# Two-layer hybrid network: recurrent and attention mixers, MLA, Fourier mixing, FFN

A Trainium2 kernel in Tile, and a series of changes to it. Each change is traced through the code, then its result is given.

The kernel keeps the activations as eight [128, 512] tiles with features on partitions and runs mixer, attention, Fourier and feed-forward stages over them. Each weight slab is loaded by DMA and split into a high and a low F32R part, and `mm3` sums three matmuls into a PSUM bank. The recurrent mixers build 64-token chunk matrices, and `core` inverts the within-chunk system with three passes, forms a transition and an input term per chunk, and carries the state through eight chunks. Tiles come from tagged pools (`BUFS` for the SBUF pool `fp`, two banks for each of four PSUM tags), and `stream` sets the tag and the priority of the work inside it. Semaphores are generated from the tracked reads and writes of each tile, and a tile waits for a slot of its tag until an earlier holder is released.

## The inputs

The reference program's inputs, by name, type and shape:

~~~text
x: float32 [1, 512, 1024]
ffn_norm: float32 [2, 2, 1024]
ffn_w_gate: float32 [2, 2, 1024, 2816]
ffn_w_up: float32 [2, 2, 1024, 2816]
ffn_w_down: float32 [2, 2, 2816, 1024]
mix_norm: float32 [2, 1024]
w_in: float32 [2, 1024, 3280]
w_out: float32 [2, 1024, 1024]
att_q_norm: float32 [2, 64]
att_k_norm: float32 [2, 64]
rwkv_mu: float32 [2, 896]
rwkv_w0: float32 [2, 256]
rwkv_w_up: float32 [2, 32, 256]
rwkv_a0: float32 [2, 256]
rwkv_a_up: float32 [2, 32, 256]
rwkv_g_up: float32 [2, 64, 256]
rwkv_k_k: float32 [2, 256]
rwkv_k_a: float32 [2, 256]
rwkv_r_k: float32 [2, 4, 64]
rwkv_gn_w: float32 [2, 256]
rwkv_gn_b: float32 [2, 256]
rwkv_v0: float32 [1, 256]
rwkv_v_down: float32 [1, 256, 32]
rwkv_v_up: float32 [1, 32, 256]
gdn_conv: float32 [2, 4, 768]
gdn_a_log: float32 [2, 4]
gdn_dt_bias: float32 [2, 4]
gdn_o_norm: float32 [2, 64]
c_2: float32 [1, 1024]
ctx_2: float32 [1, 256, 1024]
c_ctx_2: float32 [1024]
ada_w_2: float32 [2, 1024, 6144]
ada_b_2: float32 [2, 6144]
norm1_g_2: float32 [2, 1024]
norm2_g_2: float32 [2, 1024]
w_in_2: float32 [1, 1024, 2208]
q_norm_g_2: float32 [1, 384]
kv_norm_g_2: float32 [1, 256]
w_uq_2: float32 [1, 384, 768]
w_ukv_2: float32 [1, 256, 1024]
q_gain_2: float32 [1, 96]
k_gain_2: float32 [1, 96]
conv_w_2: float32 [1, 3, 512]
w_o_2: float32 [1, 1024, 1024]
w_fourier_2: float32 [1, 1024, 1024]
ffn_w1_2: float32 [2, 1024, 2816]
ffn_w3_2: float32 [2, 1024, 2816]
ffn_w2_2: float32 [2, 2816, 1024]
~~~

## The kernel

This version passes the check below. Parts that the changes do not touch are left out, as marked.

~~~python
from contextlib import ExitStack, contextmanager
import math
import numpy as np
import concourse.bass as bass
import concourse.tile as tile
from concourse import mybir
from concourse._compat import with_exitstack
F32 = mybir.dt.float32
F32R = mybir.dt.float32r
I32 = mybir.dt.int32
BF16 = mybir.dt.bfloat16
AF = mybir.ActivationFunctionType
ALU = mybir.AluOpType
AX = mybir.AxisListType
D = 1024
T = 512
F = 2816
KD = D // 128
NF = F // 128
SL = 1024
EPS = 1e-6
UH = T // 2 + 2
DEC = math.exp(-0.5)
BIG = 1e30
SEL = -3e38
BUFS = {"xs": 16, "x": 8, "w": 4, "c": 17, "a": 17, "g": 12}
BANKS = {"pj": 2, "c": 2, "a": 2, "x": 2}
def _const_table():
# ... lines 29 to 41 left out
    a2 = np.concatenate([np.tile((p2 // 64).astype(f)[:, None] * inv2, 2), np.tile((p2 % 64).astype(f)[:, None] * inv2, 2)], 1).astype(f)
    sg2 = np.tile(np.repeat([-1.0, 1.0], 8), 2).astype(f)
# ... lines 44 to 53 left out
_CT = _const_table()
_CO = {}
# ... lines 56 to 59 left out
_CN = _o
_PF = [("ffn_norm0", 8), ("ffn_norm1", 8), ("mix_norm", 8), ("mu", 7), ("w0", 2), ("a0", 2), ("k_k", 2), ("k_a", 2),
       ("r_k", 2), ("gn_w", 2), ("gn_b", 2), ("v0", 2), ("conv", 24), ("o_norm", 1),
       ("q_norm", 64), ("k_norm", 64), ("a_log", 4), ("dt_bias", 4)]
_PO = {}
# ... lines 65 to 68 left out
_PN = _o
_QF = [("norm1_g0", 8), ("norm1_g1", 8), ("norm2_g0", 8), ("norm2_g1", 8), ("ada_b0", 48), ("ada_b1", 48),
       ("q_norm_g", 3), ("kv_norm_g", 2), ("conv_w", 12), ("q_gain", 96), ("k_gain", 96), ("q0", 1)]
_QO = {}
# ... lines 73 to 76 left out
_QN = _o
def bc(ap, shape):
    return ap.to_broadcast(shape)
class Net:
    def __init__(self, ctx, tc, cst):
        self.ctx, self.tc, self.nc = ctx, tc, tc.nc
        nc = self.nc
        self.xp = ctx.enter_context(tc.tile_pool(name="xp", bufs=1))
        self.sm = ctx.enter_context(tc.tile_pool(name="sm", bufs=2))
        self.fp = ctx.enter_context(tc.tile_pool(name="fp", bufs=1))
        self.wraw = ctx.enter_context(tc.tile_pool(name="wraw", bufs=3))
        self.whi = ctx.enter_context(tc.tile_pool(name="whi", bufs=2))
        self.wlo = ctx.enter_context(tc.tile_pool(name="wlo", bufs=2))
        self.ps = ctx.enter_context(tc.tile_pool(name="ps", bufs=1, space=bass.MemoryType.PSUM))
        self.dr = ctx.enter_context(tc.tile_pool(name="dr", bufs=1, space=bass.MemoryType.DRAM))
        self.cst = self.xp.tile([128, _CN], F32, name="cst")
        self.reset = self.xp.tile([128, T], BF16, name="reset")
# ... lines 94 to 100 left out
    def phase(self):
        self.base += 400000
        self.next = {}
        self.tc.cur_priority = self.base
    @contextmanager
    def stream(self, tag, level):
        old, pri = self.tag, self.tc.cur_priority
        key = (tag, level)
        self.tag, self.tc.cur_priority = tag, self.next.get(key, self.base + int(level * 40000))
        yield
        self.next[key] = self.tc.cur_priority
        self.tag, self.tc.cur_priority = old, pri
    def c(self, name):
        o, n = _CO[name]
        return self.cst[:, o:o + n]
    def f(self, name="f", dt=F32, tag=None):
        tag = tag or self.tag
        return self.fp.tile([128, T], dt, tag=tag, name=name, bufs=BUFS[tag])
    def bank(self, name="bank", tag=None):
        tag = tag or {"w": "pj", "g": "x"}.get(self.tag, self.tag)
        return self.ps.tile([128, 512], F32, tag=tag, name=name, bufs=BANKS[tag])
    def s(self, shape, name, bufs=2):
        return self.sm.tile(shape, F32, tag=f"{self.tag}_{name}", name=name, bufs=bufs)
    def slab(self, src, k, n):
        nc = self.nc
        raw = self.wraw.tile([128, SL], F32, tag="wraw", name="wraw")
        hi = self.whi.tile([128, SL], F32R, tag="whi", name="whi")
        lo = self.wlo.tile([128, SL], F32R, tag="wlo", name="wlo")
        nc.sync.dma_start(out=raw[:, :k * n].rearrange("p (k n) -> p k n", k=k), in_=src)
        nc.scalar.copy(out=hi[:, :k * n], in_=raw[:, :k * n])
        nc.vector.tensor_sub(out=lo[:, :k * n], in0=raw[:, :k * n], in1=hi[:, :k * n].bitcast(F32))
        v = lambda t: t[:, :k * n].rearrange("p (k n) -> p k n", k=k)
        return v(hi), v(lo)
    def mm3(self, out, wh, wl, xh, xl, start, stop):
        mm = self.nc.tensor.matmul
        mm(out, lhsT=wh, rhs=xh, start=start, stop=False)
        mm(out, lhsT=wh, rhs=xl, start=False, stop=False)
        mm(out, lhsT=wl, rhs=xh, start=False, stop=stop)
    def split(self, src, hi, lo):
        self.nc.scalar.copy(out=hi, in_=src)
        self.nc.vector.tensor_sub(out=lo, in0=src, in1=hi.bitcast(F32))
    def rsqrt(self, src, n, eps):
        nc = self.nc
        v, y, t = self.s([128, n], f"rsv{n}"), self.s([128, n], f"rsy{n}"), self.s([128, n], f"rst{n}")
# ... lines 145 to 155 left out
        return y
    def rsqrt3(self, src, n, eps):
        nc = self.nc
        v, y, t = self.s([128, n], f"rsv{n}"), self.s([128, n], f"rsy{n}"), self.s([128, n], f"rst{n}")
        nc.vector.tensor_scalar(out=v, in0=src, scalar1=eps, scalar2=None, op0=ALU.add)
        nc.vector.tensor_scalar(out=y.bitcast(I32), in0=v.bitcast(I32), scalar1=-0.5, scalar2=float(0x5f3759df),
                                op0=ALU.mult, op1=ALU.add)
        for _ in range(3):
            nc.vector.tensor_mul(out=t, in0=y, in1=y)
            nc.vector.scalar_tensor_tensor(out=t, in0=t, scalar=-0.5, in1=v, op0=ALU.mult, op1=ALU.mult)
            nc.vector.scalar_tensor_tensor(out=y, in0=t, scalar=1.5, in1=y, op0=ALU.add, op1=ALU.mult)
        return y
# ... lines 168 to 181 left out
    def rms(self, acc, ones, nt, eps, tag=None, copy=True):
# ... lines 183 to 197 left out
        r = self.xp.tile([128, T], F32, tag="rstd", name="rstd", bufs=1)
        nc.vector.tensor_copy(out=r[:, :nt * 128], in_=b[:, :nt * 128])
        return rc, r
    def sumsq(self, xs, w=T):
        nc = self.nc
        acc = None
        for i, x in enumerate(xs):
            sq = self.f("sq")
            nc.scalar.activation(out=sq[:, :w], in_=x, func=AF.Square)
            if i + 1 == len(xs):
                return [acc, sq]
            if acc is not None:
                nc.vector.tensor_add(out=sq[:, :w], in0=acc[:, :w], in1=sq[:, :w])
            acc = sq
# ... lines 212 to 276 left out
class Mix:
    def __init__(self, net, l, x, par, w_in, lup, v_down, v_up, w_out, vfirst):
# ... lines 279 to 283 left out
        xd = n.dr.tile([128, KD, T], F32, name=f"xd{l}")
        for k in range(KD):
            nc.sync.dma_start(out=xd[:, k], in_=x[k])
        self.lp = net.xp.tile([128, 256], F32, tag="lp", name="lp")
# ... lines 288 to 293 left out
        def go(part, tag="c", level=0):
            with n.stream(tag, level):
                next(part, None)
# ... lines 297 to 340 left out
    def p(self, name, j=None):
        o, n = _PO[name]
        return self.par[:, o:o + n] if j is None else self.par[:, o + j:o + j + 1]
    def proj_fm(self, c0, n=128):
        with self.n.stream("w", 2):
            wh, wl = self.n.slab(self.w_in[:, c0:c0 + n].rearrange("(k p) n -> p k n", p=128), KD, n)
            b = self.n.bank("pf")
            for k in range(KD):
                self.n.mm3(b[:n], wh[:, k], wl[:, k], self.xh[k], self.xl[k], k == 0, k == KD - 1)
            P = self.n.f("pz")
            self.nc.vector.tensor_mul(out=P[:n], in0=b[:n], in1=self.r[:n])
        return P
    def proj_tm(self, c0, evac, tiles=range(4)):
        with self.n.stream("w", 2):
# ... lines 355 to 368 left out
            for j, t in enumerate(tiles):
                evac(t, bs[j // 2][:, (j % 2) * 256:(j % 2 + 1) * 256])
    def tr(self, out, in_):
        self.nc.tensor.transpose(out, in_, self.n.c("ident")[:in_.shape[0], :in_.shape[0]])
    def misc(self):
        nc, n = self.nc, self.n
        t = self.proj_fm(0, 80)
        b = n.bank("mxt")
        for i in range(4):
            self.tr(b[:, i * 80:(i + 1) * 80], t[:80, i * 128:(i + 1) * 128])
        self.xt = n.xp.tile([128, 4, 80], F32, tag="xt", name="xt")
        nc.scalar.copy(out=self.xt, in_=b[:, :320].rearrange("p (t c) -> p t c", t=4))
    def rope_tables(self, g):
        nc = self.nc
        cd = self.n.c("cosd").rearrange("p (t c) -> p t c", t=4)
        sd = self.n.c("sind").rearrange("p (t c) -> p t c", t=4)
        ab = self.n.f("ropet").rearrange("p (a t c) -> p a t c", a=2, t=4)
        a, b = ab[:, 0], ab[:, 1]
        g3 = g.rearrange("p (o c) -> p o c", o=1)
        nc.gpsimd.tensor_mul(out=a, in0=cd, in1=bc(g3, [128, 4, 64]))
        for h in range(2):
            o, s = slice(h * 32, h * 32 + 32), slice(32 - h * 32, 64 - h * 32)
            nc.gpsimd.tensor_mul(out=b[:, :, o], in0=sd[:, :, o], in1=bc(g3[:, :, s], [128, 4, 32]))
        return a, b
    def rope(self, x, a, b, nh, out):
        nc = self.nc
        x3 = x.rearrange("p (h c) -> p h c", h=nh)
        u3 = self.n.f("rpu", tag="x")[:, :nh * 64].rearrange("p (h c) -> p h c", h=nh)
        w = lambda m: bc(m.rearrange("p (o c) -> p o c", o=1), [128, nh, m.shape[1]])
        for h in range(2):
            o, s = slice(h * 32, h * 32 + 32), slice(32 - h * 32, 64 - h * 32)
            nc.vector.tensor_mul(out=u3[:, :, o], in0=x3[:, :, s], in1=w(b[:, o]))
        nc.gpsimd.tensor_mul(out=out, in0=x3, in1=w(a))
        nc.vector.tensor_add(out=out, in0=out, in1=u3)
# ... lines 403 to 415 left out
    def proj_q(self, c0, tiles=range(4)):
        qs = {t: self.n.f("qtm") for t in tiles}
        for s in range(2):
            self.proj_tm(c0 + s * 256, lambda t, b: self.nc.scalar.activation(
                out=qs[t][:, s * 256:(s + 1) * 256], in_=b, func=AF.Copy, scale=self.rc[:, t:t + 1]), tiles)
        return qs
    def index_in(self):
        nc, n = self.nc, self.n
        sm = self.sm
        cd = n.c("cosd").rearrange("p (t c) -> p t c", t=4)
        sd = n.c("sind").rearrange("p (t c) -> p t c", t=4)
        ki2 = n.f("ki2").rearrange("p (t a c) -> p t a c", t=4, a=2)
        for t in range(4):
            self.rope(self.xt[:, t, 0:64], cd[:, t], sd[:, t], 1, ki2[:, t, 0:1, :])
            nc.gpsimd.tensor_copy(out=ki2[:, t, 1, :], in_=ki2[:, t, 0, :])
        b = n.bank("kiT")
        for t in range(4):
            self.tr(b[:, t * 128:(t + 1) * 128], ki2[:, t].rearrange("p a c -> p (a c)"))
        self.kih, self.kil = n.f("kih", F32R), n.f("kil", F32R)
        n.split(b, self.kih, self.kil)
# ... lines 436 to 442 left out
        mk = n.xp.tile([128, 1152], BF16, tag="px", name="msk")
        self.msk = [n.c("cm"), mk[:, 0:256], mk[:, 256:640], mk[:, 640:1152]]
    def index(self, t):
# ... lines 446 to 449 left out
        acc = n.f("acc")
        nc.gpsimd.memset(acc[:, :w - 128], 0.0)
        nc.gpsimd.tensor_copy(out=acc[:, w - 128:w], in_=n.c("cm"))
        for h in range(8):
            b = n.bank("lg")
            nc.tensor.matmul(b[:, :w], lhsT=q[h], rhs=self.kih[:, :w], start=True, stop=False)
            nc.tensor.matmul(b[:, :w], lhsT=q[h], rhs=self.kil[:, :w], start=False, stop=True)
            nc.scalar.activation(out=b[:, :w], in_=b[:, :w], func=AF.Relu, scale=self.wabs[:, t, h:h + 1])
            nc.vector.scalar_tensor_tensor(out=acc[:, :w], in0=b[:, :w], scalar=self.wsgn[:, t, h:h + 1],
# ... lines 459 to 465 left out
    def att_in(self):
        nc, n, sm = self.nc, self.n, self.sm
        kk, sq = n.f("kk"), n.f("ksq")
        self.v = n.f("v").rearrange("p (t c) -> p t c", t=4)
        def evac(t, b):
            nc.scalar.activation(out=kk[:, t * 128:(t + 1) * 128], in_=b[:, 0:128], func=AF.Copy, scale=self.rc[:, t:t + 1])
            nc.scalar.activation(out=self.v[:, t], in_=b[:, 128:256], func=AF.Copy, scale=self.rc[:, t:t + 1])
        self.proj_tm(592, evac)
        yield
# ... lines 475 to 480 left out
        for t in range(4):
# ... lines 482 to 484 left out
            nc.vector.tensor_mul(out=kr[:, :, 1, :], in0=kr[:, :, 0, :], in1=s)
            nc.gpsimd.tensor_copy(out=kr[:, :, 0, :], in_=kr[:, :, 1, :])
            for g in range(2):
                self.tr(b[g][:, t * 128:(t + 1) * 128], kr[:, g].rearrange("p a c -> p (a c)"))
        self.kh = [n.f(f"kh{g}", F32R) for g in range(2)]
        self.kl = [n.f(f"kl{g}", F32R) for g in range(2)]
# ... lines 491 to 503 left out
    def att_out(self):
        n = self.n
        for i in range(4):
            self.yh[i], self.yl[i] = n.f(f"yh{i}", F32R, "xs"), n.f(f"yl{i}", F32R, "xs")
            for t in range(4):
                ts = slice(t * 128, (t + 1) * 128)
                n.split(self.o[t][:, i * 128:(i + 1) * 128], self.yh[i][:, ts], self.yl[i][:, ts])
    def att(self, t, sb, pb):
        nc, n, sm = self.nc, self.n, self.sm
        self.rope(self.q[t], self.qab[0][:, t], self.qab[1][:, t], 8, self.q[t].rearrange("p (h c) -> p h c", h=8))
        qs = self.stack_q(self.q[t])
        w = (t + 1) * 128
        mx, nb, se, ri = [n.s([128, 8], f"sx{j}") for j in range(4)]
        o = n.bank("o", "x")
        qsc = self.qsc
        for g in range(2):
            p = [n.f("p", tag="x") for _ in range(4)]
            for r in range(4):
                h = g * 4 + r
                b = n.bank("s", sb)
                nc.tensor.matmul(b[:, :w], lhsT=qs[h], rhs=self.kh[g][:, :w], start=True, stop=False)
                nc.tensor.matmul(b[:, :w], lhsT=qs[h], rhs=self.kl[g][:, :w], start=False, stop=True)
                nc.vector.tensor_tensor_reduce(out=p[r][:, :w], in0=b[:, :w], in1=self.msk[t], scale=1.0, scalar=-3e38,
                                               op0=ALU.add, op1=ALU.max, accum_out=mx[:, h:h + 1])
                c = slice(t * 8 + h, t * 8 + h + 1)
                hs = slice(h, h + 1)
                nc.vector.scalar_tensor_tensor(out=nb[:, hs], in0=mx[:, hs], scalar=-1.0, in1=qsc[:, c], op0=ALU.mult, op1=ALU.mult)
                nc.scalar.activation(out=p[r][:, :w], in_=p[r][:, :w], func=AF.Exp, bias=nb[:, hs],
                                     scale=qsc[:, c], accum_out=se[:, hs])
                nc.vector.reciprocal(out=ri[:, hs], in_=se[:, hs])
                nc.scalar.activation(out=p[r][:, :w], in_=p[r][:, :w], func=AF.Copy, scale=ri[:, hs])
            for s in range(t + 1):
                b = n.bank("pT", pb)
                for r in range(4):
                    self.tr(b[:, r * 128:(r + 1) * 128], p[r][:, s * 128:(s + 1) * 128])
                pT = n.f("pT", tag="x")
                (nc.scalar.copy if s % 2 else nc.vector.tensor_copy)(out=pT, in_=b)
                for e in range(2):
                    nc.tensor.matmul(o[e * 64:(e + 1) * 64, g * 256:(g + 1) * 256],
                                     lhsT=self.v[:, s, g * 64:g * 64 + 64],
                                     rhs=pT.rearrange("p (a e q) -> p a e q", a=2, e=2)[:, :, e, :],
                                     start=(s == 0 and g == 0), stop=(s == t and g == 1))
        self.o.append(n.f("oe"))
        nc.scalar.copy(out=self.o[t], in_=o)
    def half(self, name):
        return [self.n.f(name).rearrange("p (i c) -> p i c", i=4) for _ in range(2)]
    def core(self, G, R, KH, RT, PC, extra=None, beta=None):
        nc, n, sm = self.nc, self.n, self.sm
        n.uid += 1
        s1 = n.dr.tile([64, 2064], F32, name=f"s1_{n.uid}")
        s2 = n.dr.tile([2, 64, 256], F32, name=f"s2_{n.uid}")
# ... lines 555 to 563 left out
        X = x16[:, 0].rearrange("p (r c) -> p r c", r=16)
        nc.gpsimd.memset(x16[:, 0], 0.0)
        nc.gpsimd.memset(x16[:, 0, 0:256:17], 1.0)
        for s in range(15):
            a, m = 15 - s, s + 1
# ... lines 569 to 579 left out
        def expand(xs, t):
            for th in range(2):
                nc.vector.tensor_mul(out=t[th].rearrange("p i (g c) -> p i g c", g=8),
                                     in0=bc(xs[:, th * 4:th * 4 + 4].rearrange("p i (o c) -> p i o c", o=1), [128, 4, 8, 16]),
                                     in1=bc(m16, [128, 4, 8, 16]))
        X0 = self.half("X0")
        expand(xs[0], X0)
        w2 = lambda m, k=2: bc(m.rearrange("p (o c) -> p o c", o=1), [128, k, m.shape[1]])
        for th in range(2):
            for e in range(2):
                L = G[th][e][:, :, 0:128]
                nc.vector.tensor_mul(out=L, in0=L, in1=w2(n.c("off16")))
        def prod(lhs, rhs, fin):
            for th in range(2):
                b = n.bank("lv")
                for i in range(4):
                    nc.tensor.matmul(b[:, i * 128:(i + 1) * 128], lhsT=lhs[th][:, i], rhs=rhs(th, i) if callable(rhs) else rhs[th][:, i],
                                     start=(i == 0), stop=(i == 3))
                fin(th, b.rearrange("p (i c) -> p i c", i=4))
        ST = self.half("ST")
        prod(X0, lambda th, i: G[th][i % 2][:, i // 2, 0:128], lambda h, b: nc.scalar.copy(out=ST[h], in_=b))
        v = R
        for _ in range(3):
            w = self.half("v") if v is R else v
            for h in range(2):
                b = n.bank("lv")
                nc.tensor.matmul(b, lhsT=n.c("ident"), rhs=R[h].rearrange("p i c -> p (i c)"), start=True, stop=False)
                for i in range(4):
                    nc.tensor.matmul(b[:, i * 128:(i + 1) * 128], lhsT=ST[h][:, i], rhs=v[h][:, i], start=False, stop=(i == 3))
                nc.scalar.copy(out=w[h], in_=b.rearrange("p (i c) -> p i c", i=4))
            v = w
        XT0 = self.half("XT0")
        expand(xs[1], XT0)
        WU = self.half("WU")
        if beta is None:
            prod(XT0, v, lambda h, b: nc.scalar.copy(out=WU[h], in_=b))
        else:
            prod(XT0, v, lambda h, b: nc.vector.tensor_mul(
                out=WU[h].rearrange("p (u e) c -> p u e c", e=2), in0=b.rearrange("p (u e) c -> p u e c", e=2),
                in1=bc(beta[:, 2 * h:2 * h + 2], [128, 2, 2, 128])))
        blocks = [(th, u, e) for th in range(2) for u in range(2) for e in range(2)]
        es = lambda e: slice(e * 64, e * 64 + 64)
        tok = lambda th, u: slice(th * 256 + u * 128, th * 256 + u * 128 + 128)
        bR = n.bank("bR")
        for th, u, e in blocks:
            nc.tensor.matmul(bR[es(e), tok(th, u)], lhsT=WU[th][:, 2 * u + e, 0:64], rhs=G[th][e][:, u, 128:256],
                             start=(th + u == 0), stop=(th + u == 2))
        nc.vector.tensor_add(out=RT, in0=bR, in1=RT)
        DG = n.f("DG").rearrange("p (c k) -> p c k", c=8)
        nc.gpsimd.tensor_mul(out=DG, in0=w2(n.c("i64"), 8), in1=bc(PC, [128, 8, 64]))
        MB = [[n.f("MB").rearrange("p (a u c) -> p a u c", a=2, u=2) for _ in range(2)] for _ in range(2)]
        for th in range(2):
            for cp in range(2):
                nc.gpsimd.memset(MB[th][cp], 0.0)
        for cp in range(2):
            cs = slice(cp * 64, cp * 64 + 64)
            b = n.bank("bMB")
            col = lambda a, th, u: slice(a * 256 + (th * 2 + u) * 64, a * 256 + (th * 2 + u) * 64 + 64)
            nc.tensor.matmul(b[:, 0:256], lhsT=n.c("ident"), rhs=DG[:, cp::2], start=True, stop=False)
            for th, u, e in blocks:
                nc.tensor.matmul(b[es(e), col(0, th, u)], lhsT=WU[th][cs, 2 * u + e, 0:64], rhs=KH[cs, th * 4 + 2 * u + e],
                                 start=False, stop=False)
            for th, u, e in blocks:
                i = th * 4 + 2 * u + e
                nc.tensor.matmul(b[es(e), col(1, th, u)], lhsT=KH[cs, i], rhs=WU[th][cs, 2 * u + e, 64:128], start=False,
                                 stop=(th + u == 2 and extra is None))
                if extra is not None:
                    nc.tensor.matmul(b[es(e), col(1, th, u)], lhsT=extra[0][cs, i], rhs=extra[1][cs, i], start=False, stop=(th + u == 2))
            for th in range(2):
                for e in range(2):
                    nc.scalar.copy(out=MB[th][cp][es(e), :, :, es(e)],
                                   in_=b[es(e)].rearrange("p (a t u k) -> p t a u k", a=2, t=2, u=2)[:, th])
        yield
        bY = n.bank("bY")
        for th, u, e in blocks:
            nc.tensor.matmul(bY[es(e), tok(th, u)], lhsT=WU[th][:, 2 * u + e, 64:128], rhs=G[th][e][:, u, 128:256],
                             start=(th + u == 0), stop=False)
        S = self.half("S")
        mb = lambda a, c: MB[c // 4][c % 2][:, a, c % 4 // 2]
        st = lambda c: mb(1, 0) if c == 1 else S[c // 4][:, c % 4]
        for c in range(1, 8):
            nc.tensor.matmul(bY[:, c * 64:c * 64 + 64], lhsT=st(c), rhs=RT[:, c * 64:c * 64 + 64], start=False, stop=(c == 7))
            if c < 7:
                b = n.bank("bS")
                nc.tensor.matmul(b[:, 0:128], lhsT=n.c("ident"), rhs=mb(1, c), start=True, stop=False)
                nc.tensor.matmul(b[:, 0:128], lhsT=mb(0, c), rhs=st(c), start=False, stop=True)
                nc.scalar.copy(out=st(c + 1), in_=b[:, 0:128])
        return bY
    def compact(self, sq, sel):
        b = self.n.bank("cmp")
        for t in range(4):
            self.nc.tensor.matmul(b[:, 2 * t:2 * t + 2], lhsT=sq[:, t * 128:(t + 1) * 128], rhs=self.n.c(sel), start=(t == 0), stop=(t == 3))
        return b[:, 0:8]
    def spread(self, y):
        b = self.n.bank("spr")
        w = self.n.f("wide")
        self.nc.scalar.copy(out=w.rearrange("p (i c) -> p i c", i=8), in_=bc(y.rearrange("p (i o) -> p i o", o=1), [128, 8, 64]))
        for t in range(4):
            self.nc.tensor.matmul(b[:, t * 128:(t + 1) * 128], lhsT=w[:, t * 128:(t + 1) * 128],
                                  rhs=self.n.c("ident"), start=(t == 0), stop=(t == 3))
        return b
    def to_tm(self, x):
        b = self.n.bank("tm")
        for t in range(4):
            self.tr(b[:, t * 128:(t + 1) * 128], x[:, t * 128:(t + 1) * 128])
        return b.rearrange("p (i c) -> p i c", i=8)
    def shifted(self, c0, j, out):
        nc = self.nc
        P = self.proj_fm(c0)
        nc.scalar.activation(out=out, in_=P, func=AF.Copy, scale=self.omu[:, j:j + 1])
        nc.vector.scalar_tensor_tensor(out=out[:, 1:T], in0=P[:, 0:T - 1], scalar=self.p("mu", j), in1=out[:, 1:T],
                                       op0=ALU.mult, op1=ALU.add)
        return out
    def rwkv_in(self):
# ... lines 694 to 703 left out
        if not self.l:
            for hp in range(2):
                nc.sync.dma_start(out=self.vfirst[hp], in_=self.vs[hp])
        else:
            lv = n.f("lv")
            v_down, v_up = lv[:, 0:64], lv[:32, 64:320]
            nc.sync.dma_start(out=v_down, in_=self.v_down)
            nc.sync.dma_start(out=v_up, in_=self.v_up)
# ... lines 712 to 716 left out
            for hp in range(2):
                b = n.bank("vu")
                nc.tensor.matmul(b, lhsT=v_up[:, hp * 128:(hp + 1) * 128], rhs=vd[:32], start=True, stop=True)
                s, d, vf = [n.f(nm, tag="ca"[hp]) for nm in ("s", "d", "vf")]
                nc.sync.dma_start(out=vf, in_=self.vfirst[hp])
# ... lines 722 to 725 left out
    def rwkv_kr(self, hp):
        c0 = self.c0r
        k = self.shifted(c0 + 256 + hp * 128, 2 + hp, self.n.f("k"))
        return k, self.shifted(c0 + hp * 128, hp, self.n.f("r"))
    def rwkv(self, hp):
# ... lines 731 to 733 left out
        for j in (slice(0, 32), slice(32, 64)):
            b = n.bank("z")
            nc.tensor.matmul(b, lhsT=self.lp[j, hp * 128:(hp + 1) * 128], rhs=self.lo[j], start=True, stop=True)
            z.append(b)
        sg, a = n.f("sg"), n.f("a")
# ... lines 739 to 755 left out
        b = n.bank("bon")
        nc.tensor.matmul(b, lhsT=ro, rhs=bon, start=True, stop=True)
        nc.vector.tensor_mul(out=bon, in0=b, in1=v)
        e1, e2, e3 = n.f("e1"), n.f("e2"), n.f("e3")
# ... lines 760 to 762 left out
        AR = [n.f("AR").rearrange("p (u a c) -> p u a c", u=2, a=2) for _ in range(2)]
        hv = lambda x, th: x[:, th * 256:(th + 1) * 256].rearrange("p (u c) -> p u c", u=2)
        for th in range(2):
            nc.vector.scalar_tensor_tensor(out=AR[th][:, :, 0, :], in0=hv(kkn, th), scalar=-1.0, in1=hv(e1, th), op0=ALU.mult, op1=ALU.mult)
# ... lines 767 to 777 left out
        R = self.half("R")
# ... lines 779 to 784 left out
        BH, KH, V = [n.f(nm).rearrange("p (i c) -> p i c", i=8) for nm in ("BH", "KH", "V")]
# ... lines 786 to 790 left out
        GB = [[n.f("GB").rearrange("p (u c) -> p u c", u=2) for e in range(2)] for th in range(2)]
        def within(src, dst, th):
            for e in range(2):
                es = slice(e * 64, e * 64 + 64)
                b = n.bank("G")
                for u in range(2):
                    t = th * 2 + u
                    nc.tensor.matmul(b[:, u * 256:(u + 1) * 256], lhsT=src[es, t * 128:(t + 1) * 128],
                                     rhs=AR[th][es, u].rearrange("p a c -> p (a c)"), start=(u == 0), stop=(u == 1))
                nc.vector.tensor_mul(out=dst[e], in0=b.rearrange("p (u c) -> p u c", u=2), in1=m2)
        for th in range(2):
            within(be, GB[th], th)
        YE = n.f("YE")
        for th in range(2):
            GK = [n.f("GK").rearrange("p (u c) -> p u c", u=2) for e in range(2)]
# ... lines 806 to 816 left out
        RT = n.f("RT")
# ... lines 818 to 835 left out
    def conv(self, c0, j, name):
        nc = self.nc
        P = self.proj_fm(c0)
        o, t = self.n.f(name), self.n.f("cv")
        nc.scalar.activation(out=t, in_=P, func=AF.Copy, scale=self.p("conv", 18 + j))
        for i in range(3):
            d = 3 - i
            nc.vector.scalar_tensor_tensor(out=t[:, d:T], in0=P[:, 0:T - d], scalar=self.p("conv", i * 6 + j), in1=t[:, d:T],
                                           op0=ALU.mult, op1=ALU.add)
        nc.scalar.activation(out=o, in_=t, func=AF.Sigmoid)
        nc.vector.tensor_mul(out=o, in0=o, in1=t)
        return o
# ... lines 848 to 872 left out
    def gdn(self, hp):
# ... lines 874 to 896 left out
        KQ = [n.f("KQ").rearrange("p (u a c) -> p u a c", u=2, a=2) for _ in range(2)]
# ... lines 898 to 904 left out
        R = self.half("R")
        KH = n.f("KH").rearrange("p (i c) -> p i c", i=8)
# ... lines 907 to 915 left out
        DD, GA = [[[n.f(nm).rearrange("p (u c) -> p u c", u=2) for e in range(2)] for th in range(2)] for nm in ("DD", "GA")]
# ... lines 917 to 955 left out
class Block2:
    def __init__(self, net, par):
        self.n, self.tc, self.nc, self.par = net, net.tc, net.nc, par
        self.sm = net.sm
        self.tr = lambda out, in_: self.nc.tensor.transpose(out, in_, net.c("ident")[:in_.shape[0], :in_.shape[0]])
    def p(self, name):
        o, n = _QO[name]
        return self.par[:, o:o + n]
    def ada(self, w, cc):
        nc, n = self.nc, self.n
        self.mod, self.G = [], []
        for l in range(2):
            m = n.xp.tile([128, 2, 48], F32, name=f"mod{l}")
            o = self.p(f"ada_b{l}")
            for c in ((0,) if l else (1, 0)):
                nj = 16 if c else 48
                for a in range(2):
                    act = n.xp.tile([128, D // 2], F32, tag="act", name="act")
                    acc = m[:, c] if a else n.xp.tile([128, 48], F32, tag="acc2", name="acc2")
                    nc.scalar.dma_start(out=act, in_=cc[c, :, a * 512:(a + 1) * 512])
                    nc.scalar.activation(out=act, in_=act, func=AF.Silu)
                    for j in range(0, nj, 2):
                        raw = n.wraw.tile([128, SL], F32, tag="wraw", name="araw")
# ... lines 979 to 989 left out
            G = n.xp.tile([128, 3, 8], F32, name=f"G{l}")
# ... lines 991 to 995 left out
    def mv(self, l, j, c=0):
        return self.mod[l][:, c, j * 8:(j + 1) * 8]
    def proj(self, w, c0, m, hi, lo, width=T, bk="pj"):
        n = self.n
        wh, wl = n.slab(w[:, c0:c0 + m].rearrange("(k p) n -> p k n", p=128), KD, m)
        b = n.bank("pf", bk)
        for k in range(KD):
            n.mm3(b[:m, :width], wh[:, k], wl[:, k], hi[k], lo[k], k == 0, k == KD - 1)
        return b
# ... lines 1005 to 1045 left out
    def rope32(self, x, t):
        nc, n = self.nc, self.n
        nt, nh = x.shape[1], x.shape[2]
        cos2 = n.c("cos2").rearrange("p (t o c) -> p t o c", t=4, o=1)[:, t:t + nt]
        sin2 = n.c("sin2").rearrange("p (t o c) -> p t o c", t=4, o=1)[:, t:t + nt]
        u = n.f("ru", tag="w")[:, :nt * nh * 32].rearrange("p (t h c) -> p t h c", t=nt, h=nh)
        for a in range(4):
            o, s = slice(a * 8, a * 8 + 8), slice((a ^ 1) * 8, (a ^ 1) * 8 + 8)
            nc.vector.tensor_mul(out=u[:, :, :, o], in0=x[:, :, :, s], in1=bc(sin2[:, :, :, o], [128, nt, nh, 8]))
        nc.vector.tensor_mul(out=x, in0=x, in1=bc(cos2, [128, nt, nh, 32]))
        nc.vector.tensor_add(out=x, in0=x, in1=u)
    def context(self, ctx):
        nc, n = self.nc, self.n
        with n.stream("w", 0.0005):
            ct = [n.f("ctx", tag="xs") for _ in range(4)]
            for k in range(4):
                nc.sync.dma_start(out=ct[k].rearrange("p (k c) -> p k c", k=2), in_=ctx[:, 2 * k:2 * k + 2])
            ct = [ct[k // 2][:, (k % 2) * 256:(k % 2 + 1) * 256] for k in range(KD)]
            r = n.rms(n.sumsq(ct, 256), "od", 2, EPS)[1]
        with n.stream("w", 0.004):
            self.ctx = n.split_mod(ct, self.G[0][:, 2], self.mv(0, 0, 1), 256, r)
        yield
    def mla(self, x, w_in, w_uq, w_ukv, w_o):
        nc, n, sm = self.nc, self.n, self.sm
        G, mv = self.G[0], self.mv
        xd = n.dr.tile([128, KD, T], F32, name="xd2")
        px = n.xp.tile([128, 12, 32], F32, tag="px", name="px")
# ... lines 1073 to 1090 left out
        with n.stream("c", 0.5):
            qg, kg = self.p("q_gain"), self.p("k_gain")
            gg = sm.tile([128, 64], F32, name="gg2", bufs=1)
# ... lines 1094 to 1097 left out
            for hp in range(4):
                wh, wl = n.slab(w_uq[:, hp * 192:(hp + 1) * 192].rearrange("(k p) n -> p k n", p=128), 3, 192)
                for th in range(2):
# ... lines 1101 to 1108 left out
                    Q = q[hp][th]
# ... lines 1110 to 1131 left out
            kss = n.s([128, 48], "kss2", 1)
            for half in range(2):
                wh, wl = n.slab(w_ukv[:, half * 512:(half + 1) * 512].rearrange("(k p) n -> p k n", p=128), 2, 512)
                for t in range(6):
                    (lh, ll), ts = lat[t // 4], slice((t % 4) * 128, (t % 4 + 1) * 128)
# ... lines 1137 to 1141 left out
                    b3 = b.rearrange("p (h a c) -> p h a c", h=4, a=2)
                    for a, d in enumerate((kn, V)):
                        nc.scalar.activation(out=d[t][:, half * 4:half * 4 + 4], in_=b3[:, :, a], func=AF.Copy,
                                             scale=krc[t // 4][:, t % 4:t % 4 + 1])
            for t in range(6):
# ... lines 1147 to 1160 left out
        def keys(hp):
            Qs, Ks = [], []
            for e in range(2):
                b = n.bank("qT", "x")
                for t in range(4):
                    self.tr(b[:96, t * 128:(t + 1) * 128], q[hp][t // 2][:, t % 2, e])
                Qs.append((n.f("Qh", F32R)[:96], n.f("Ql", F32R)[:96]))
                n.split(b[:96], *Qs[e])
            k2 = []
            for th in range(3):
                k2.append(n.f("k2", tag="c")[:, 0:384].rearrange("p (t h c) -> p t h c", t=2, h=2))
                for tt in range(2):
                    t = 2 * th + tt
                    rs = krs[:, t, 2 * hp:2 * hp + 2].rearrange("p (h o) -> p h o", o=1)
                    nc.vector.tensor_mul(out=k2[th][:, tt, :, 0:64], in0=kn[t][:, 2 * hp:2 * hp + 2], in1=bc(rs, [128, 2, 64]))
                    nc.gpsimd.tensor_mul(out=k2[th][:, tt, :, 64:96], in0=bc(per[:, t:t + 1], [128, 2, 32]), in1=bc(rs, [128, 2, 32]))
            for e in range(2):
                b = n.bank("kT", "x")
                for t in range(4):
                    self.tr(b[:96, t * 128:(t + 1) * 128], k2[t // 2][:, t % 2, e])
                Ks.append((n.f("Kh", F32R)[:96], n.f("Kl", F32R)[:96]))
                n.split(b[:96], *Ks[e])
            b = n.bank("kT", "x")
            for e in range(2):
                for t in range(2):
                    self.tr(b[:96, (2 * e + t) * 128:(2 * e + t + 1) * 128], k2[2][:, t, e])
            Kc = (n.f("Kh", F32R)[:96], n.f("Kl", F32R)[:96])
            n.split(b[:96], *Kc)
            return Qs, [[Ks[e], tuple(k[:, e * 256:(e + 1) * 256] for k in Kc)] for e in range(2)]
        def attend(hp, Qs, Ks, t):
# ... lines 1191 to 1194 left out
            for e in range(2):
                (Qh, Ql), tag, ce = Qs[e], "ac"[e], c[:, e:e + 1]
                m, f = n.s([128, 5], f"m2{e}"), n.s([128, 6], f"se2{e}")
                ps = []
                for s, w in enumerate((T, 256)):
                    Kh, Kl = Ks[e][s]
                    b = n.bank("s2", tag)
                    nc.tensor.matmul(b[:, :w], lhsT=Qh[:, ts], rhs=Kh, start=True, stop=False)
                    nc.tensor.matmul(b[:, :w], lhsT=Qh[:, ts], rhs=Kl, start=False, stop=False)
                    nc.tensor.matmul(b[:, :w], lhsT=Ql[:, ts], rhs=Kh, start=False, stop=True)
                    nc.vector.tensor_reduce(out=m[:, s:s + 1], in_=b[:, :w], axis=AX.X, op=ALU.max)
                    nc.vector.scalar_tensor_tensor(out=m[:, 2 + s:3 + s], in0=m[:, s:s + 1], scalar=-1.0, in1=ce, op0=ALU.mult, op1=ALU.mult)
                    p = pb[:, e * 256:(e + 1) * 256] if s else n.f("p2", tag="w")
                    nc.scalar.activation(out=p[:, :w], in_=b[:, :w], func=AF.Exp, bias=m[:, 2 + s:3 + s], scale=ce, accum_out=f[:, s:s + 1])
                    ps.append(p)
                nc.vector.tensor_tensor(out=m[:, 4:5], in0=m[:, 2:3], in1=m[:, 3:4], op=ALU.min)
                nc.scalar.activation(out=m[:, 0:2], in_=m[:, 2:4], func=AF.Exp, bias=m[:, 4:5], scale=-1.0)
                nc.vector.tensor_mul(out=f[:, 2:4], in0=f[:, 0:2], in1=m[:, 0:2])
                nc.vector.tensor_add(out=f[:, 4:5], in0=f[:, 2:3], in1=f[:, 3:4])
                nc.vector.reciprocal(out=f[:, 5:6], in_=f[:, 4:5])
                nc.vector.tensor_scalar(out=m[:, 0:2], in0=m[:, 0:2], scalar1=f[:, 5:6], scalar2=None, op0=ALU.mult)
                for s, w in enumerate((T, 256)):
                    nc.vector.tensor_scalar(out=ps[s][:, :w], in0=ps[s][:, :w], scalar1=m[:, s:s + 1], scalar2=None, op0=ALU.mult)
                    b = n.bank("pT2", "pj")
                    for i in range(w // 128):
                        self.tr(b[:, i * 128:(i + 1) * 128], ps[s][:, i * 128:(i + 1) * 128])
                    pT[e][s] = n.f("pT2", tag="a")
                    (nc.scalar.copy if s or e else nc.vector.tensor_copy)(out=pT[e][s][:, :w], in_=b[:, :w])
            o = n.bank("o2", "x")
            for s in range(6):
                for e in range(2):
                    nc.tensor.matmul(o[e * 64:(e + 1) * 64, 0:128], lhsT=V[s][:, 2 * hp + e], rhs=pT[e][s // 4][:, (s % 4) * 128:(s % 4 + 1) * 128],
                                     start=(s == 0), stop=(s == 5))
            n.split(o[:, 0:128], yh[hp][:, ts], yl[hp][:, ts])
        with n.stream("a", 1):
            sets = [keys(0)]
            for hp in range(4):
                yh[hp], yl[hp] = n.f("yh", F32R, "xs"), n.f("yl", F32R, "xs")
                for t in range(4):
                    attend(hp, *sets[hp], t)
                    if t == 0 and hp < 3:
                        with n.stream("ga"[hp % 2], 1):
                            sets.append(keys(hp + 1))
# ... lines 1238 to 1242 left out
    def fourier(self, x, cd, ct, wf, wq):
# ... lines 1244 to 1246 left out
        A = [[None] * 2 for _ in range(4)]
        for gp in range(2):
            for t in range(4):
                ts = slice(t * 128, (t + 1) * 128)
                b = n.bank("f1", "pcax"[t] + ("j" if t == 0 else ""))
                for e in range(2):
                    o = b[:, e * 256:(e + 1) * 256]
# ... lines 1254 to 1261 left out
        PQ = [[None] * 4 for _ in range(2)]
        N = [n.f("N", tag="g") for _ in range(2)]
        for a in range(2):
# ... lines 1265 to 1274 left out
            for g in range(4):
                h, l = [n.f("PQ", F32R, "xs")[:, :UH] for _ in range(2)]
                if a:
                    m = self.par[:, _QO["q0"][0]:_QO["q0"][0] + 1]
                    nc.scalar.activation(out=h, in_=bs[g][:, :UH], func=AF.Copy, scale=m)
                    nc.vector.scalar_tensor_tensor(out=l, in0=bs[g][:, :UH], scalar=m, in1=h.bitcast(F32), op0=ALU.mult, op1=ALU.subtract)
                else:
                    n.split(bs[g][:, :UH], h, l)
                PQ[a][g] = (h, l)
# ... lines 1284 to 1298 left out
        for dq in range(4):
# ... lines 1300 to 1305 left out
            for gp in range(2):
                raw = n.wraw.tile([128, SL], F32, tag="wraw", name="wraw")
                sd = n.wraw.tile([128, SL], F32, tag="wraw", name="wsum")
                hi = n.whi.tile([128, SL], F32R, tag="whi", name="whi")
                lo = n.wlo.tile([128, SL], F32R, tag="wlo", name="wlo")
                v = lambda t: t.rearrange("p (e a c) -> p e a c", e=2, a=2)
                nc.sync.dma_start(out=raw.rearrange("p (e c) -> p e c", e=2), in_=wf[dq, :, 2 * gp:2 * gp + 2])
                for a, op in enumerate((ALU.add, ALU.subtract)):
                    nc.vector.tensor_tensor(out=v(sd)[:, :, a], in0=v(raw)[:, :, a], in1=v(raw)[:, :, 1 - a], op=op)
                nc.scalar.copy(out=hi, in_=sd)
                nc.vector.tensor_sub(out=lo, in0=sd, in1=hi.bitcast(F32))
                for e in range(2):
                    g = 2 * gp + e
                    for a in range(2):
                        for j in range(2):
                            c = slice(j * 128, (j + 1) * 128)
                            n.mm3(bs[a][j][:, :UH], v(hi)[:, e, a, c], v(lo)[:, e, a, c], *PQ[a][g], a == 1 and g == 0, g == 3)
            for j in range(2):
                d = 2 * dq + j
# ... lines 1325 to 1332 left out
    def ffn(self, x, l, w1, w3, w2, fill=iter(())):
        n = self.n
        n.ffn(x, (*n.split_mod(x, self.G[l][:, 1], self.mv(l, 3)), None), w1, w3, w2, self.mv(l, 5), fill=fill)
@with_exitstack
def kernel_body(ctx: ExitStack, tc: tile.TileContext, a: dict, out: bass.AP):
    nc = tc.nc
    n = Net(ctx, tc, a["cst"])
    par2 = n.xp.tile([128, _QN], F32, name="par2")
    x = [n.f("x", tag="x") for _ in range(KD)]
    pars = [n.sm.tile([128, _PN], F32, name=f"par{l}", bufs=1) for l in range(2)]
# ... lines 1343 to 1353 left out
    vf = [n.dr.tile([128, T], F32, name=f"vf{hp}") for hp in range(2)]
    b2 = Block2(n, par2)
    fill = b2.ada(a["ada_w"], a["cc"])
    for l in range(2):
        par = pars[l]
        P = lambda nm: par[:, _PO[nm][0]:_PO[nm][0] + 8]
# ... lines 1360 to 1377 left out
def _layout(i):
# ... lines 1379 to 1382 left out
    for l in range(2):
        d = {"ffn_norm0": fm(i["ffn_norm"][l, 0]), "ffn_norm1": fm(i["ffn_norm"][l, 1]), "mix_norm": fm(i["mix_norm"][l]),
             "mu": fm(i["rwkv_mu"][l]), "v0": fm(i["rwkv_v0"][0]), "conv": fm(i["gdn_conv"][l]),
             "o_norm": np.tile(np.asarray(i["gdn_o_norm"][l]), 2)[:, None], "q_norm": row(i["att_q_norm"][l]),
# ... lines 1387 to 1390 left out
    A, R = 1352, 1352 + 896
# ... lines 1392 to 1418 left out
def kernel(**inputs):
    import concourse.bacc as _bacc
    from concourse.bass_utils import run_bass_kernel_spmd as _run
    nc = _bacc.Bacc("TRN2", target_bir_lowering=False, num_devices=1)
    arrays = _layout(inputs)
    aps = {k: nc.dram_tensor(f"in_{k}_dram", v.shape, mybir.dt.from_np(v.dtype), kind="ExternalInput").ap() for k, v in arrays.items()}
    out = nc.dram_tensor("out_0_dram", (128, KD, T), F32, kind="ExternalOutput").ap()
    with tile.TileContext(nc) as tc:
        kernel_body(tc, aps, out)
    r = _run(nc, [{f"in_{k}_dram": v for k, v in arrays.items()}], core_ids=[0])
    y = np.asarray(r.results[0]["out_0_dram"])
    return np.ascontiguousarray(y.transpose(2, 1, 0).reshape(1, T, D))
~~~

## The check

Each version is built for the chip and then run in the instruction-level simulator with its race detector on. The run must end, and the outputs must be finite and agree with the reference within bounds. A version can fail by a data race (a PSUM bank conflict among them), a semaphore race, a deadlock, NaN or inf, wrong values, a read of memory that it has not written, or a refusal by the build. The simulator fills memory that was never written with NaN and refuses most reads of bytes that still belong to an earlier tile. Tile gives a tile its slot at its first write; tiles of one tag take their slots in the order in which the code first writes them, while other ready work may be reordered; a deadlock over slots is found when the kernel is built.

## Change 1, to the kernel above

~~~diff
--- before.py
+++ after.py
@@ -601,12 +601,7 @@
         v = R
         for _ in range(3):
             w = self.half("v") if v is R else v
-            for h in range(2):
-                b = n.bank("lv")
-                nc.tensor.matmul(b, lhsT=n.c("ident"), rhs=R[h].rearrange("p i c -> p (i c)"), start=True, stop=False)
-                for i in range(4):
-                    nc.tensor.matmul(b[:, i * 128:(i + 1) * 128], lhsT=ST[h][:, i], rhs=v[h][:, i], start=False, stop=(i == 3))
-                nc.scalar.copy(out=w[h], in_=b.rearrange("p (i c) -> p i c", i=4))
+            prod(ST, v, lambda h, b: nc.vector.tensor_add(out=w[h], in0=b, in1=R[h]))
             v = w
         XT0 = self.half("XT0")
         expand(xs[1], XT0)
~~~

In each of the three passes in `core`, the `ident` matmul that put `R[h]` into the bank is removed, and `prod` multiplies `ST` by `v` while a vector `tensor_add` adds `R[h]` during evacuation. Two things are to be checked: whether every column block of the `lv` bank starts without an earlier partial sum, and whether `w[h]` is overwritten only after the matmuls reading `v[h]` finish.

For each `th`, `prod` takes one `lv` bank and issues four matmuls into `b[:, i * 128:(i + 1) * 128]` with `start=(i == 0)`. Each output spans 128 partitions, so the first one's start covers all four quadrants. The Trainium skill's PSUM page states that a start clears the written-bits of the whole 2 KiB bank on those quadrants. Blocks 1 to 3 name disjoint columns whose bits are clear, so each overwrites. Every block is `ST` times `v` alone, and `tensor_add`, with one PSUM and one SBUF input, adds `R[h]` once.

In the first pass `v` is `R` and `w` is a fresh `half("v")`, so `R` is not overwritten. In passes two and three `w` is `v`. The add for `h` reads all 512 columns of `b`, which the four matmuls reading `v[h]` produce, and the tracked dependencies on `b` and `v[h]` hold it until they finish. Half 1's matmuls read only `ST[1]` and `v[1]`, and its add reads their bank and `R[1]`, so writing `w[0]` earlier cannot disturb it. The lambda runs inside `prod`, in the pass that made its `w`.

Verdict: it passes the check.

Result: the version passed the check.

## Change 2, on top of change 1

~~~diff
--- before.py
+++ after.py
@@ -518,6 +518,7 @@
         qsc = self.qsc
         for g in range(2):
             p = [n.f("p", tag="x") for _ in range(4)]
+            dg = [n.sm.tile([128, 128], F32, tag="dg", name="dg", bufs=4) for _ in range(4)]
             for r in range(4):
                 h = g * 4 + r
                 b = n.bank("s", sb)
@@ -622,18 +623,17 @@
         nc.vector.tensor_add(out=RT, in0=bR, in1=RT)
         DG = n.f("DG").rearrange("p (c k) -> p c k", c=8)
         nc.gpsimd.tensor_mul(out=DG, in0=w2(n.c("i64"), 8), in1=bc(PC, [128, 8, 64]))
-        MB = [[n.f("MB").rearrange("p (a u c) -> p a u c", a=2, u=2) for _ in range(2)] for _ in range(2)]
+        M, B = self.half("M"), self.half("B")
         for th in range(2):
-            for cp in range(2):
-                nc.gpsimd.memset(MB[th][cp], 0.0)
+            nc.gpsimd.memset(M[th], 0.0)
+            nc.gpsimd.memset(B[th], 0.0)
         for cp in range(2):
             cs = slice(cp * 64, cp * 64 + 64)
             b = n.bank("bMB")
             col = lambda a, th, u: slice(a * 256 + (th * 2 + u) * 64, a * 256 + (th * 2 + u) * 64 + 64)
-            nc.tensor.matmul(b[:, 0:256], lhsT=n.c("ident"), rhs=DG[:, cp::2], start=True, stop=False)
             for th, u, e in blocks:
                 nc.tensor.matmul(b[es(e), col(0, th, u)], lhsT=WU[th][cs, 2 * u + e, 0:64], rhs=KH[cs, th * 4 + 2 * u + e],
-                                 start=False, stop=False)
+                                 start=(th + u == 0), stop=False)
             for th, u, e in blocks:
                 i = th * 4 + 2 * u + e
                 nc.tensor.matmul(b[es(e), col(1, th, u)], lhsT=KH[cs, i], rhs=WU[th][cs, 2 * u + e, 64:128], start=False,
@@ -642,23 +642,23 @@
                     nc.tensor.matmul(b[es(e), col(1, th, u)], lhsT=extra[0][cs, i], rhs=extra[1][cs, i], start=False, stop=(th + u == 2))
             for th in range(2):
                 for e in range(2):
-                    nc.scalar.copy(out=MB[th][cp][es(e), :, :, es(e)],
-                                   in_=b[es(e)].rearrange("p (a t u k) -> p t a u k", a=2, t=2, u=2)[:, th])
+                    v = lambda a: a[es(e), cp::2, es(e)]
+                    src = lambda a: b[es(e), a * 256 + th * 128:a * 256 + (th + 1) * 128].rearrange("p (u k) -> p u k", u=2)
+                    nc.vector.tensor_add(out=v(M[th]), in0=src(0), in1=DG[es(e), th * 4 + cp:th * 4 + 4:2])
+                    nc.scalar.copy(out=v(B[th]), in_=src(1))
         yield
         bY = n.bank("bY")
         for th, u, e in blocks:
             nc.tensor.matmul(bY[es(e), tok(th, u)], lhsT=WU[th][:, 2 * u + e, 64:128], rhs=G[th][e][:, u, 128:256],
                              start=(th + u == 0), stop=False)
         S = self.half("S")
-        mb = lambda a, c: MB[c // 4][c % 2][:, a, c % 4 // 2]
-        st = lambda c: mb(1, 0) if c == 1 else S[c // 4][:, c % 4]
+        st = lambda c: B[0][:, 0] if c == 1 else S[c // 4][:, c % 4]
         for c in range(1, 8):
             nc.tensor.matmul(bY[:, c * 64:c * 64 + 64], lhsT=st(c), rhs=RT[:, c * 64:c * 64 + 64], start=False, stop=(c == 7))
             if c < 7:
                 b = n.bank("bS")
-                nc.tensor.matmul(b[:, 0:128], lhsT=n.c("ident"), rhs=mb(1, c), start=True, stop=False)
-                nc.tensor.matmul(b[:, 0:128], lhsT=mb(0, c), rhs=st(c), start=False, stop=True)
-                nc.scalar.copy(out=st(c + 1), in_=b[:, 0:128])
+                nc.tensor.matmul(b[:, 0:128], lhsT=M[c // 4][:, c % 4], rhs=st(c), start=True, stop=True)
+                nc.vector.tensor_add(out=st(c + 1), in0=b[:, 0:128], in1=B[c // 4][:, c % 4])
         return bY
     def compact(self, sq, sel):
         b = self.n.bank("cmp")
~~~

`MB` becomes separate `M` and `B` tiles, vector adds replace the `ident` matmuls that supplied `DG` and `mb(1, c)`, and `att` requests `dg` tiles. Two things are to be checked: whether the `dg` requests, as `att` uses them, leave a buildable slot schedule, and whether `start=(th + u == 0)` and the `cp::2` slices give each chunk's `M` and `B` exactly its own terms.

The new line in `att` calls `n.sm.tile` for `dg`, and no line writes or reads those tiles. A slot is given at the first write, so they never hold one and nothing waits for one. `M` and `B` are two 2 KiB tiles each, four in all as `MB` was, first written by four memsets at the same point. After the `yield`, `core` needs 4 `G`, 2 `WU`, 1 `RT`, 4 `M` and `B` and 2 `S` tiles: 13 of 17 slots.

Blocks with `th + u == 0` exist once per `e`. Each writes 64 partitions, so its start clears the written-bits of the whole bank in its own two quadrants; every other column group is overwritten at first touch, and only `extra` accumulates. Chunk `c` is `4*th + 2*u + cp`. `v(M[th])` picks indices `cp` and `cp + 2`, `src(0)` the columns `th * 128 + u * 64`, and `DG` the entries `th * 4 + cp` and two further, so all three name the same chunk. `M[c // 4][:, c % 4]` and `B[c // 4][:, c % 4]` read that chunk back, with zeros off the diagonal blocks.

Verdict: it passes the check.

Result: the version passed the check.

## Change 3, on top of change 2

~~~diff
--- before.py
+++ after.py
@@ -518,7 +518,6 @@
         qsc = self.qsc
         for g in range(2):
             p = [n.f("p", tag="x") for _ in range(4)]
-            dg = [n.sm.tile([128, 128], F32, tag="dg", name="dg", bufs=4) for _ in range(4)]
             for r in range(4):
                 h = g * 4 + r
                 b = n.bank("s", sb)
@@ -1209,10 +1208,15 @@
                 nc.vector.reciprocal(out=f[:, 5:6], in_=f[:, 4:5])
                 nc.vector.tensor_scalar(out=m[:, 0:2], in0=m[:, 0:2], scalar1=f[:, 5:6], scalar2=None, op0=ALU.mult)
                 for s, w in enumerate((T, 256)):
-                    nc.vector.tensor_scalar(out=ps[s][:, :w], in0=ps[s][:, :w], scalar1=m[:, s:s + 1], scalar2=None, op0=ALU.mult)
+                    dg = n.sm.tile([128, 128], F32, tag="dg", name="dg", bufs=4)
+                    if s:
+                        nc.vector.tensor_scalar(out=dg, in0=n.c("ident"), scalar1=m[:, s:s + 1], scalar2=None, op0=ALU.mult)
+                    else:
+                        nc.scalar.activation(out=dg, in_=n.c("ident"), func=AF.Copy, scale=m[:, s:s + 1])
                     b = n.bank("pT2", "pj")
                     for i in range(w // 128):
-                        self.tr(b[:, i * 128:(i + 1) * 128], ps[s][:, i * 128:(i + 1) * 128])
+                        nc.tensor.matmul(b[:, i * 128:(i + 1) * 128], lhsT=ps[s][:, i * 128:(i + 1) * 128], rhs=dg,
+                                         start=(i == 0), stop=(i == w // 128 - 1))
                     pT[e][s] = n.f("pT2", tag="a")
                     (nc.scalar.copy if s or e else nc.vector.tensor_copy)(out=pT[e][s][:, :w], in_=b[:, :w])
             o = n.bank("o2", "x")
~~~

The `dg` request moves from `att` to `attend`, where a diagonal matrix of `m[:, s:s + 1]` serves as matmul `rhs`, so transposing and scaling `ps[s]` happen together. Two things are to be checked: whether each column block of `b` equals the transposed block with every query scaled by its own factor, and whether four `dg` slots fit in SBUF and are reused only after their readers finish.

`dg` is `ident` with row q multiplied by that query's `m[:, s:s + 1]`. A matmul computes `lhsT.T @ rhs`, so element (k, q) of block `i` sums `ps[s][p, i*128+k] * dg[p, q]` over p. Only p = q is nonzero, which leaves the transposed element times query q's factor. `ps[s]` is written by Exp in all `w` columns with the row maximum taken off, so the zero products add 0. The first block's start clears the bank over 128 partitions, and the three blocks (or one) after it overwrite disjoint columns.

A `dg` slot is 128 × 4 = 512 bytes, so four take 2 KiB per partition. The removed `att` line named the same tag, shape and `bufs=4`, so the pool asks for no more than in the version it starts from. One `attend` call writes four `dg` tiles; the fifth, in the next call, waits for the first one's four matmuls. Those need a `pj` bank, which is emptied into a `pT2` tile, which the same call's `o2` matmuls free. None of these needs the fifth `dg` or a later one, so no circle forms.

Verdict: it passes the check.

Result: the version passed the check.

## Change 4, to the kernel above

~~~diff
--- before.py
+++ after.py
@@ -635,7 +635,8 @@
             cs = slice(cp * 64, cp * 64 + 64)
             b = n.bank("bMB")
             col = lambda a, th, u: slice(a * 256 + (th * 2 + u) * 64, a * 256 + (th * 2 + u) * 64 + 64)
-            nc.tensor.matmul(b[:, 0:256], lhsT=n.c("ident"), rhs=DG[:, cp::2], start=True, stop=False)
+            for e in range(2):
+                nc.tensor.matmul(b[es(e), 0:256], lhsT=n.c("i64")[es(e)], rhs=DG[es(e), cp::2], start=True, stop=False)
             for th, u, e in blocks:
                 nc.tensor.matmul(b[es(e), col(0, th, u)], lhsT=WU[th][cs, 2 * u + e, 0:64], rhs=KH[cs, th * 4 + 2 * u + e],
                                  start=False, stop=False)
~~~

The full `ident` matmul that writes `DG` into `b[:, 0:256]` becomes two half-size matmuls, one per `es(e)`, with `i64` as the stationary operand. Two things are to be checked: whether matmuls reading different partition halves never write the same bank and quadrants of `b` at once, and whether `n.c("i64")[es(e)]` is an identity in both halves.

For e = 1 the new matmul reads `n.c("i64")[es(e)]` and `DG[es(e), cp::2]` on partitions 64 to 127 and writes `b[es(e), 0:256]`: row tile 64, output quadrants 2 and 3. At `cp` = 0, `cs` is 0 to 63, so block (th, u, e) = (0, 0, 1) reads `WU[0]` and `KH` on partitions 0 to 63: row tile 0. It writes columns 0 to 63 of the same bank in the same quadrants. The code puts only block (0, 0, 0) between the two, and no wait.

Program order fixes the order of starts and ends, yet matmuls on different row tiles run concurrently. The Trainium skill's PSUM page states that two such writes to one bank and quadrant collide and that software must order them. So the 64-column write can overlap the 256-column one. At `cp` = 1 the roles mirror for e = 0.

`DG` is `i64` times `PC` over 128 partitions and 64 columns, so `i64` serves as a 64 by 64 identity in either half. The operand is right; the unordered writes are a race, on the chip too.

Verdict: it fails with a data race.

Result: the version failed with a data race.

~~~text
PsumBankConflict: PSUM bank conflict (core 0): PE WRITE(bMB_4241) and the earlier PE WRITE(bMB_4241) both use PSUM bank 0, partitions 64-95, and nothing orders them: the earlier instruction is PE instruction #2451 and engine PE is only synchronized with PE instructions through #2446. PSUM collision: two Tensor Engine matmuls from different row tiles (stationary operands at SBUF partitions 64 and 0, tiling mode 64x64) write the same PSUM bank quadrant (partitions 64-127 and 64-127) without ordering. The PE array runs different row tiles of one tiling mode concurrently; on trn2 this is NRT error 1004 (PSUM_COLLISION) at 4 or more fp32 columns per matmul and silently wrong sums at 1-2 columns. Order the two with a semaphore wait, or put them on different banks. (neuron-cc's scheduler fences such pairs, in a pass concourse does not run; Tile serializes the accesses to each PSUM bank.)
[cut]
~~~

## Change 5, to the kernel above

~~~diff
--- before.py
+++ after.py
@@ -635,10 +635,9 @@
             cs = slice(cp * 64, cp * 64 + 64)
             b = n.bank("bMB")
             col = lambda a, th, u: slice(a * 256 + (th * 2 + u) * 64, a * 256 + (th * 2 + u) * 64 + 64)
-            nc.tensor.matmul(b[:, 0:256], lhsT=n.c("ident"), rhs=DG[:, cp::2], start=True, stop=False)
             for th, u, e in blocks:
                 nc.tensor.matmul(b[es(e), col(0, th, u)], lhsT=WU[th][cs, 2 * u + e, 0:64], rhs=KH[cs, th * 4 + 2 * u + e],
-                                 start=False, stop=False)
+                                 start=(th + u == 0), stop=False)
             for th, u, e in blocks:
                 i = th * 4 + 2 * u + e
                 nc.tensor.matmul(b[es(e), col(1, th, u)], lhsT=KH[cs, i], rhs=WU[th][cs, 2 * u + e, 64:128], start=False,
~~~

The `ident` matmul that writes `DG` into `b[:, 0:256]` is removed, and the first `WU` by `KH` matmul for each `e` now carries `start`. Two things are to be checked: whether `mb(0, c)` holds every term by which the recurrence must multiply `st(c)`, and whether `start=(th + u == 0)` clears the written-bits for all columns of both partition halves before accumulation.

`DG` is `i64` times `PC`, which puts a chunk's decay of the carried state on the diagonal. The removed matmul was its only reader; gpsimd still fills `DG`, and nothing uses it. `b[:, 0:256]` now receives only the `WU` by `KH` products, and the scalar copy moves them alone into the `a` = 0 part of `MB`.

The step sums `mb(1, c)` and `mb(0, c)` times `st(c)`, so `mb(0, c)` has to be the decay diagonal plus that product. `st(1)` is `mb(1, 0)` and stays right. From c = 1 on, `st(2)` to `st(7)` lose the decayed previous state. They multiply `RT` into columns 128 to 511 of `bY`, six of the eight chunks.

The blocks with `th + u == 0` are (0, 0, 0) and (0, 0, 1). Each writes 64 partitions, and its start clears the written-bits of all 512 columns in its two quadrants, so together they cover the bank. Every later column group, `a` = 1 included, is overwritten at first touch. The accumulation is clean; the missing diagonal term makes the output wrong.

Verdict: it gives wrong values.

Result: the version gave wrong values.

~~~text
output 0 (1, 512, 1024): relative error 8.102e-01 (under 2e-2 is asked for); farthest at (0, 384, 475): -138.9708709716797 for 146.93153381347656
~~~
